# A change to a kernel

A Trainium2 kernel in raw Bass. Each change is traced through the code before it is run; then its result is given, and at the end why.

## The inputs

From the reference program:

~~~python
D_MODEL = 1024
BATCH = 1
SEQ = 512
DEPTH = 1
CHUNK = 64
PLE_DIM = 256
SB_HEADS = 8
SB_HEAD_DIM = 64
SB_WIDTH = SB_HEADS * SB_HEAD_DIM
SGU_GROUPS = 8
SGU_WIDTH = 512
SGU_GROUP_DIM = SGU_WIDTH // SGU_GROUPS
SGU_BLOCK = 128
QBLK = 128
N_EXPERTS = 32
TOP_K = 4
D_EXPERT = 1024
SWIGLU_ALPHA = 1.702
SWIGLU_LIMIT = 7.0
MOE_BLOCK = 128
EPS = 1e-6
SPLITS = (SB_WIDTH, SB_WIDTH, SB_WIDTH, SGU_WIDTH, SGU_WIDTH, D_MODEL, D_MODEL)
IN_COLS = sum(SPLITS)
kernel_name = 'hybrid_stickbreak_sgu_moe_block'
_drawn_inputs = setup_inputs
def setup_inputs(seed: int = 0) -> dict:
    key = jax.random.key(seed)
    ks = jax.random.split(key, 24)
    f32 = jnp.float32
    nrm = lambda k, shape, s: jax.random.normal(k, shape, f32) * s
    gain = lambda k, shape: 1.0 + 0.02 * jax.random.normal(k, shape, f32)
    return {
        'x': jax.random.normal(ks[0], (BATCH, SEQ, D_MODEL), f32),
        'p': jax.random.normal(ks[1], (DEPTH, BATCH, SEQ, PLE_DIM), f32),
        'g_mix': gain(ks[2], (DEPTH, D_MODEL)),
        'w_in': nrm(ks[3], (DEPTH, D_MODEL, IN_COLS), D_MODEL ** -0.5),
        'w_out_a': nrm(ks[4], (DEPTH, SB_WIDTH, D_MODEL), SB_WIDTH ** -0.5),
        'w_out_b': nrm(ks[5], (DEPTH, SGU_WIDTH, D_MODEL), SGU_WIDTH ** -0.5),
        'w_out': nrm(ks[6], (DEPTH, D_MODEL, D_MODEL), D_MODEL ** -0.5),
        'sgu_norm': gain(ks[7], (DEPTH, SGU_WIDTH)),
        'sgu_w': nrm(ks[8], (DEPTH, SGU_GROUPS, SGU_BLOCK, SGU_BLOCK), SGU_BLOCK ** -0.5),
        'sgu_b': 1.0 + 0.02 * jax.random.normal(ks[9], (DEPTH, SGU_GROUPS, SGU_BLOCK), f32),
        'g_moe': gain(ks[10], (DEPTH, D_MODEL)),
        'w_router': nrm(ks[11], (DEPTH, D_MODEL, N_EXPERTS), D_MODEL ** -0.5),
        'b_router': nrm(ks[12], (DEPTH, N_EXPERTS), 0.01),
        'w1': nrm(ks[13], (DEPTH, N_EXPERTS, D_MODEL, 2 * D_EXPERT), D_MODEL ** -0.5),
        'b1': nrm(ks[14], (DEPTH, N_EXPERTS, 2 * D_EXPERT), 0.02),
        'w2': nrm(ks[15], (DEPTH, N_EXPERTS, D_EXPERT, D_MODEL), D_EXPERT ** -0.5),
        'b2': nrm(ks[16], (DEPTH, N_EXPERTS, D_MODEL), 0.02),
        'g_ple': gain(ks[17], (DEPTH, D_MODEL)),
        'w_ple_gate': nrm(ks[18], (DEPTH, D_MODEL, D_MODEL), D_MODEL ** -0.5),
        'w_ple_proj': nrm(ks[19], (DEPTH, PLE_DIM, D_MODEL), PLE_DIM ** -0.5),
        'g_final': gain(ks[20], (D_MODEL,)),
    }
def setup_inputs(seed=0):
    import zlib
    import numpy as np
    out = dict(_drawn_inputs(seed))
    spreads = {}
    factors = {'b1': 6.145, 'b2': 7.048, 'g_ple': 45.33, 'g_final': 8.691}
    for name, (base, spread) in spreads.items():
        noise = np.random.default_rng([zlib.crc32(name.encode()), seed]).standard_normal(out[name].shape)
        drawn = base * np.exp(spread * noise) if base else spread * noise
        out[name] = jnp.asarray(drawn.astype(out[name].dtype))
    for name, factor in factors.items():
        out[name] = (out[name] * factor).astype(out[name].dtype)
    return out
~~~

## The kernel

This version passes the check below. Parts that the changes do not touch are left out, as marked.

~~~python
from contextlib import ExitStack
import concourse.bass as bass
from concourse import mybir
ALU = mybir.AluOpType
ACT = mybir.ActivationFunctionType
F32 = mybir.dt.float32
BF16 = mybir.dt.bfloat16
I32 = mybir.dt.int32
U32 = mybir.dt.uint32
AX_X = mybir.AxisListType.X
P = 128
EPS = 1e-6
SWIGLU_ALPHA = 1.702
SWIGLU_LIMIT = 7.0
TOP_K = 4
SLOTS = 64
SGU_CHUNK = 64
def hybrid_block(nc, x, p, g_mix, w_in, w_out_a, w_out_b, w_out, sgu_norm, sgu_w, sgu_b, g_moe, w_router,
                 b_router, w1, b1, w2, b2, g_ple, w_ple_gate, w_ple_proj, g_final, out, dbg=None):
    T, D = x.shape[1], x.shape[2]
    NT = T // P
    KD = D // P
    WIDTH = w_out_a.shape[1]
    KW = WIDTH // P
    HD = 64
    HP = WIDTH // (2 * HD)
    GROUPS = sgu_w.shape[1]
    E = w_router.shape[2]
    DE = w2.shape[2]
    PLE = p.shape[3]
    KP = PLE // P
    MAX_BLOCKS = (E * (SLOTS - 1) + T * TOP_K) // SLOTS
    NG = MAX_BLOCKS + 1
    ROWS = T + SLOTS
    CH = KD * WIDTH
    assert CH == 4096 and D == 1024 and DE == 1024 and NT == 4 and E == 32
    with ExitStack() as ctx:
        def sb(name, shape, dt=F32):
            return ctx.enter_context(nc.sbuf_tensor(name, shape, dt))
        def sem(name):
            return ctx.enter_context(nc.semaphore(name))
        c_rows = nc.dram_tensor("c_rows", (T, D), F32).ap()
        acc_rows = nc.dram_tensor("acc_rows", (ROWS, D), F32).ap()
        acc_halves = acc_rows.rearrange("r (h n) -> (r h) n", h=2)
        arena = sb("arena", [P, 11 * CH])
        def chunk(i, lo=0, n=CH):
            return arena[:, i * CH + lo:i * CH + lo + n]
        w1_buf = [[arena[:, (2 * e + b) * 2 * CH:(2 * e + b + 1) * 2 * CH].rearrange("p (k n) -> p k n", k=KD)
                   for b in range(2)] for e in range(2)]
        w2lo_buf = [chunk(8 + e).rearrange("p (k n) -> p k n", k=4) for e in range(2)]
        w2hi_buf = chunk(10).rearrange("p (k n) -> p k n", k=4)
        aT = chunk(0).rearrange("p (k t) -> p k t", k=KD)
        gateB = chunk(1).rearrange("p (k t) -> p k t", k=KD)
# ... lines 54 to 97 left out
        gate_tab = sb("gate_tab", [P, NG])
        cum_i = sb("cum_i", [P, E + 1], I32)
        g_idx = sb("g_idx", [SLOTS, 1], I32)
        s_idx = sb("s_idx", [P, 1], I32)
        g_moe_bc = xg
        ATT = (NT + 3 + 2 + 1) * P
# ... lines 104 to 119 left out
        cum_f = sb("cum_f", [P, E + 1])
        base64 = sb("base64", [P, E])
        zeros_e = sb("zeros_e", [P, E])
        posm = sb("posm", [P, NT, E])
        pos = sb("pos", [P, NT * TOP_K])
        pos_i = sb("pos_i", [P, 3, NT * TOP_K], I32)
        pos_f = sb("pos_f", [P, 2, NT * TOP_K])
        tab_t = xT[:, 0:2, :]
        ps = ctx.enter_context(nc.psum_tensor("ps", [P, 8, 512], F32))
        s = {n: sem(n) for n in (
            "x_in", "small_in", "g_bc_in", "wm_in", "bias_in", "x_again", "const_dve", "const_pool", "ident_ok",
            "sq_done", "rms_ok", "sqrt_done", "xn_ok", "xT_tr", "aT_act", "aT_dve", "wm_tr", "wmT_ok",
            "unit_done", "evac_act", "evac_dve", "z_done", "tri_done",
            "abs_ok", "ln_ok", "exp_ok", "sp_ok", "sp_masked", "w_ok", "w_masked",
            "ln_stats", "ln_std", "vs_ok", "ob_ok", "ob_tmp", "merged_ok", "oa_ok",
            "h_ok", "h_sq", "h_var", "h_std", "c_ok", "c_tr", "cT_ok", "logit_done", "c_written", "acc_done",
            "top_ok", "gexp_ok", "mask_ok", "rank_done", "route_ok", "table_done", "tables_ok",
            "dve_step", "act_step", "pool_step", "bias_ok",
            "w2hi_in", "tx_done", "xg_in", "xT_ok", "hA_done", "hB_done", "glu_ok", "sig_ok", "act_ok",
            "tA_done", "actT_ok", "mm2lo_done", "y_done", "y_ok", "y_free", "sel_ok", "moe_step", "tx_turn", "dma_turn",
            "ple_in", "acc_in", "p_tr", "pT_ok", "t_sq", "t_var", "t_std", "hn_ok", "hn_tr", "hnT_act", "hnT_dve",
            "pg_done", "pg_sig", "h2_ok", "f_sq", "f_var", "f_std", "out_ok", "out_written",
        )}
        w1_in = [[sem(f"w1_in_{e}{b}") for b in range(2)] for e in range(2)]
        w2lo_in = [sem(f"w2lo_in_{e}") for e in range(2)]
        ring_in = {c: sem(f"ring_in_{c}") for c in (2, 3, 6, 7)}
        GROUP_BUF = {"q": 2, "k": 3, "v": 6, "vs": 7, "u": 2, "ga0": 3, "ga1": 6, "gb0": 7, "gb1": 2,
                     "woa": 3, "wob": 2, "wo0": 7, "wo1": 6}
        LOAD_ORDER = ["q", "k", "v", "vs", "u", "ga0", "ga1", "gb0", "gb1", "woa", "wo1", "wo0", "wob"]
        COLS = {"q": 0, "k": 1, "v": 2, "u": 3, "vs": 4, "ga0": 5, "ga1": 6, "gb0": 7, "gb1": 8}
        fill = [(g, j) for g in ("vs", "u", "ga0", "ga1", "gb0", "gb1") for j in range(4)]
        units = [(g, j) for g in ("q", "k", "v") for j in range(4)]
        pe_plan = [("unit", u) for u in units]
        PER = len(fill) // HP // 2
        for hp in range(HP):
            pe_plan.append(("z", hp))
            pe_plan += [("unit", u) for u in fill[2 * PER * hp:2 * PER * hp + PER]]
            pe_plan.append(("tri", hp))
            pe_plan += [("unit", u) for u in fill[2 * PER * hp + PER:2 * PER * (hp + 1)]]
            pe_plan.append(("unit", ("out", hp)))
            if hp == 2:
                pe_plan += [("unit", ("sv", j)) for j in range(GROUPS // 2)]
            if hp == 0:
# ... lines 163 to 165 left out
        MIX_UNITS = len(units)
        units += [("wo", j) for j in range(2 * NT)]
        ON_ACT = ("q", "v", "vs", "u", "ga0", "ga1", "gb0", "gb1", "out")
        evac_of, counts = {}, {"evac_act": 0, "evac_dve": 0}
        for u in units:
            e = "evac_act" if u[0] in ON_ACT else "evac_dve"
            counts[e] += 1
            evac_of[u] = (e, counts[e])
        unit_no = {u: i + 1 for i, u in enumerate(units)}
        def unit_bank(u):
            return ps[:, 6 + (unit_no[u] - 1) % 2, :]
# ... lines 177 to 186 left out
        def ring_wait(eng, g):
            eng.wait_ge(ring_in[GROUP_BUF[g]], ring_count[g])
        OFF = {0: 0, 1: 512, 3: 896, 2: 1024}
        w_in_v = w_in[0].rearrange("(k p) n -> p k n", p=P)
        def ring_view(g, k=KD):
            return chunk(GROUP_BUF[g]).rearrange("p (k n) -> p k n", k=k)
        x_v = x[0].rearrange("(t p) d -> p t d", p=P)
        out_v = out[0].rearrange("(t p) d -> p t d", p=P)
        w1_v = w1[0].rearrange("e (k p) n -> p e k n", p=P)
        w2_v = w2[0].rearrange("e (k p) n -> p e k n", p=P)
        wg = w1_buf[0][0]
        wproj = chunk(2, 0, 2048).rearrange("p (k n) -> p k n", k=KP)
        p_sb = chunk(2, 2048, 1024).rearrange("p (t c) -> p t c", t=NT)
# ... lines 200 to 206 left out
        pp = chunk(3, 1024, 1024)
        acc_in = [sem(f"acc_in_{t}") for t in range(NT)]
        block = ctx.enter_context(nc.Block())
        @block.sync
        def _(sp):
            for t in range(NT):
                sp.dma_start(xs[:, t, :], x_v[:, t, :]).then_inc(s["x_in"], 16)
            with nc.allow_non_contiguous_dma(reason="gains by feature on partitions: 20 kB once"):
                sp.dma_start(g_mix_c[:], g_mix[0].rearrange("(k p) -> p k", p=P)).then_inc(s["small_in"], 16)
                sp.dma_start(sgu_g_c[:], sgu_norm[0].rearrange("(k p) -> p k", p=P)).then_inc(s["small_in"], 16)
# ... lines 217 to 223 left out
            def load_group(g):
                if prev_in_buf[g]:
                    sp.wait_ge(s["unit_done"], unit_no[last_unit[prev_in_buf[g]]])
                if g in COLS:
                    src = w_in_v[:, :, COLS[g] * WIDTH:(COLS[g] + 1) * WIDTH]
                elif g in ("woa", "wob"):
                    w = w_out_a if g == "woa" else w_out_b
                    src = w[0].rearrange("(k p) n -> p k n", p=P)
                else:
                    n = int(g[2])
                    src = w_out[0].rearrange("(k p) n -> p k n", p=P)[:, 4 * n:4 * n + 4, :]
                dst = ring_view(g, src.shape[1])
                sp.dma_start(dst, src).then_inc(ring_in[GROUP_BUF[g]], 16)
            for g in LOAD_ORDER[:4]:
                load_group(g)
            sp.dma_start(g_moe_bc[:], g_moe[0:1, :].to_broadcast([P, D])).then_inc(s["g_bc_in"], 16)
            for i in range(3):
                sp.dma_start(bias_f32[32 * i:32 * i + 32, 0:2 * DE], b1[0]).then_inc(s["bias_in"], 16)
                sp.dma_start(bias_f32[32 * i:32 * i + 32, 2 * DE:3 * DE], b2[0]).then_inc(s["bias_in"], 16)
            for g in LOAD_ORDER[4:-1]:
                load_group(g)
            sp.wait_ge(s["unit_done"], unit_no[("out", HP - 1)])
            for t in range(NT):
                sp.dma_start(xs[:, t, :], x_v[:, t, :]).then_inc(s["x_again"], 16)
            load_group(LOAD_ORDER[-1])
            def load_expert(e, par, w1a_free, w1b_free, w2lo_free, w2hi_free):
                w1a_free()
                sp.dma_start(w1_buf[par][0], w1_v[:, e, :, 0:DE]).then_inc(w1_in[par][0], 16)
                w1b_free()
                sp.dma_start(w1_buf[par][1], w1_v[:, e, :, DE:2 * DE]).then_inc(w1_in[par][1], 16)
                w2lo_free()
                sp.dma_start(w2lo_buf[par], w2_v[:, e, 0:4, :]).then_inc(w2lo_in[par], 16)
                w2hi_free()
                sp.dma_start(w2hi_buf, w2_v[:, e, 4:8, :]).then_inc(s["w2hi_in"], 16)
            load_expert(0, 0,
                        lambda: sp.wait_ge(s["merged_ok"], KD),
                        lambda: sp.wait_ge(s["unit_done"], unit_no[("wob", KD - 1)]),
                        lambda: sp.wait_ge(s["unit_done"], unit_no[("wob", KD - 1)]),
                        lambda: sp.wait_ge(s["ob_ok"], GROUPS // 2))
            def h_left():
                sp.wait_ge(s["unit_done"], len(units))
                sp.wait_ge(s["acc_done"], 16 * (NT + 1))
                sp.wait_ge(s["c_ok"], NT)
            cum1 = [None]
            def first_done():
                cum1[0] = sp.value_load(cum_i[0:1, 1:2], min_val=1, max_val=MAX_BLOCKS)
                sp.wait_ge(s["y_done"], cum1[0])
            load_expert(1, 1, h_left, lambda: None,
                        lambda: sp.wait_ge(s["tables_ok"], 1), first_done)
            with sp.Fori(1, E // 2) as i:
                for par in range(2):
                    two_back = sp.value_load(cum_i[0:1, bass.ds(2 * i + par - 1, 1)], min_val=1, max_val=MAX_BLOCKS)
                    one_back = sp.value_load(cum_i[0:1, bass.ds(2 * i + par, 1)], min_val=1, max_val=MAX_BLOCKS)
                    load_expert(2 * i + par, par,
                                lambda: sp.wait_ge(s["hA_done"], two_back),
                                lambda: sp.wait_ge(s["hB_done"], two_back),
                                lambda: sp.wait_ge(s["mm2lo_done"], two_back),
                                lambda: sp.wait_ge(s["y_done"], one_back))
            e30 = sp.value_load(cum_i[0:1, E - 1:E], min_val=1, max_val=MAX_BLOCKS)
            sp.wait_ge(s["hA_done"], e30)
            sp.dma_start(w1_buf[0][0], w_ple_gate[0].rearrange("(k p) n -> p k n", p=P)).then_inc(s["ple_in"], 16)
            sp.wait_ge(s["hB_done"], e30)
            sp.dma_start(wproj, w_ple_proj[0].rearrange("(k p) n -> p k n", p=P)).then_inc(s["ple_in"], 16)
            sp.dma_start(p_sb, p[0, 0].rearrange("(t p) d -> p t d", p=P)).then_inc(s["ple_in"], 16)
            sp.dma_start(gf_bc, g_final.rearrange("(a d) -> a d", a=1).to_broadcast([P, D])).then_inc(s["ple_in"], 16)
            nb = sp.value_load(cum_i[0:1, E:E + 1], min_val=1, max_val=MAX_BLOCKS)
            sp.wait_ge(s["acc_done"], 16 * (NT + 1) + nb * 16)
            for t in range(NT):
                sp.dma_start(hf[:, t, :], acc_rows[t * P:(t + 1) * P, :]).then_inc(acc_in[t], 16)
            for t in range(NT):
                sp.wait_ge(s["out_ok"], t + 1)
                sp.dma_start(out_v[:, t, :], outs_sb[:, t, :]).then_inc(s["out_written"], 16)
            sp.wait_ge(s["out_written"], 16 * NT)
        @block.tensor
        def _(pe):
            def wait_unit_bank(u):
                n = unit_no[u]
                if n > 2:
                    e, c = evac_of[units[n - 3]]
                    pe.wait_ge(s[e], c)
# ... lines 304 to 315 left out
            def product_T(u, w, j, rhs, nk):
                for k in range(nk):
                    last = pe.matmul(unit_bank(u), w[:, k, j * P:(j + 1) * P], rhs[:, k, :],
                                     start=(k == 0), stop=(k == nk - 1))
                return last
            def unit(u):
                g, j = u
                wait_unit_bank(u)
                if g in ("q", "k", "u", "ga0", "ga1", "gb0", "gb1"):
                    if j == 0:
                        ring_wait(pe, g)
                    last = product_T(u, ring_view(g), j, aT, KD)
                elif g in ("v", "vs"):
                    if j == 0:
                        ring_wait(pe, g)
                    w = ring_view(g)
                    for k in range(KD):
                        last = pe.matmul(unit_bank(u), aT[:, k, j * P:(j + 1) * P], w[:, k, :],
                                         start=(k == 0), stop=(k == KD - 1))
                elif g == "out":
                    pe.wait_ge(s["w_masked"], 2 * (j + 1))
                    for t in range(NT):
                        for i in range(2):
                            last = pe.matmul(unit_bank(u)[HD * i:HD * i + HD, t * P:],
                                             v[:, t, (2 * j + i) * HD:(2 * j + i + 1) * HD],
                                             att_e[i][:, OFF[t]:OFF[t] + (NT - t) * P],
                                             start=(t == 0), stop=(t == NT - 1), skip_group_check=True)
                elif g == "sv":
                    pe.wait_ge(s["vs_ok"], NT)
                    pe.wait_ge(s["wmT_ok"], 1)
                    for t in range(NT):
                        for i in range(2):
                            last = pe.matmul(unit_bank(u)[64 * i:64 * i + 64, t * P:(t + 1) * P],
                                             vs[:, t, (2 * j + i) * 64:(2 * j + i + 1) * 64],
                                             wmT[:, 2 * j + i, :], start=True, stop=True, skip_group_check=True)
                elif g == "woa":
                    if j == 0:
                        ring_wait(pe, g)
                        e, c = evac_of[("out", HP - 1)]
                        pe.wait_ge(s[e], c)
                    last = product_T(u, ring_view(g, KW), j, oaT, KW)
                elif g == "wob":
                    if j == 0:
                        ring_wait(pe, g)
                        pe.wait_ge(s["ob_ok"], GROUPS // 2)
                    last = product_T(u, ring_view(g, KW), j, obT, KW)
                else:
                    t, n = j // 2, j % 2
                    if j == 0:
# ... lines 365 to 372 left out
            for kind, a in pe_plan:
                if kind == "unit":
                    unit(a)
                elif kind == "z":
                    e, c = evac_of[("q", a)]
                    pe.wait_ge(s[e], c)
                    e, c = evac_of[("k", a)]
                    pe.wait_ge(s[e], c)
                    if a == 0:
                        pe.wait_ge(s["wmT_ok"], 1)
                    else:
                        pe.wait_ge(s["w_ok"], 2 * a)
                    for t in (0, 1, 3, 2):
                        for i in range(2):
                            z = ps[:, 3 * i:3 * i + 3, :].rearrange("p b n -> p (b n)")
                            last = pe.matmul(z[:, OFF[t]:OFF[t] + (NT - t) * P],
                                             kT[HD * i:HD * i + HD, a, t * P:(t + 1) * P],
                                             qT[HD * i:HD * i + HD, a, t * P:],
                                             start=(t != 3), stop=False, skip_group_check=True)
                    last.then_inc(s["z_done"], 1)
                elif kind == "tri":
                    for i in range(2):
                        pe.wait_ge(s["sp_masked"], 2 * a + i + 1)
                        z = ps[:, 3 * i:3 * i + 3, :].rearrange("p b n -> p (b n)")
                        sp_ = att_s[i]
                        for t in range(NT):
                            for t2 in range(t, NT):
                                n = (NT - t2) * P
                                end = OFF[t] + (NT - t) * P
                                last = pe.matmul(z[:, end - n:end], (tri if t2 == t else neg1)[:, :],
                                                 sp_[:, OFF[t2]:OFF[t2] + n], start=False, stop=(t2 == NT - 1),
                                                 skip_group_check=True)
                        last.then_inc(s["tri_done"], 1)
            def c_transposes(t):
                pe.wait_ge(s["c_ok"], t + 1)
                for k in range(KD):
                    last = pe.transpose(ps[:, k // 4, (k % 4) * P:(k % 4 + 1) * P], xs[:, t, k * P:(k + 1) * P],
                                        ident[:, :])
                last.then_inc(s["c_tr"], 1)
            def logits(t):
                pe.wait_ge(s["cT_ok"], t + 1)
                for k in range(KD):
                    last = pe.matmul(ps[:, 2, t * E:(t + 1) * E], cT[:, k, :], w_router_sb[:, k, :],
                                     start=(k == 0), stop=(k == KD - 1))
                last.then_inc(s["logit_done"], 1)
            def wo(t):
                unit(("wo", 2 * t))
                unit(("wo", 2 * t + 1))
# ... lines 421 to 432 left out
            for t in range(NT):
                for t2 in range(t + 1):
                    pe.matmul(ps[:, 3, t * E:(t + 1) * E], (upper_b if t2 == t else ones_b)[:, :], mask_b[:, t2, :],
                              start=(t2 == 0), stop=(t2 == t))
            for t in range(NT):
                last = pe.matmul(ps[:, 3, NT * E:(NT + 1) * E], ones_b[:, :], mask_b[:, t, :],
                                 start=(t == 0), stop=(t == NT - 1))
            last.then_inc(s["rank_done"], 1)
            pe.wait_ge(s["route_ok"], 1)
            for j in range(NT * TOP_K):
                last = pe.matmul(ps[:, 0, 0:2 * NG], route[:, j, 0:P], route[:, j, P:P + 2 * NG],
                                 start=(j == 0), stop=(j == NT * TOP_K - 1))
            last.then_inc(s["table_done"], 1)
            def x_transposes():
                for k in range(KD):
                    last = pe.transpose(ps[:, 3, k * SLOTS:(k + 1) * SLOTS], xg[0:SLOTS, k * P:(k + 1) * P],
                                        ident[0:SLOTS, 0:SLOTS])
                last.then_inc(s["tx_done"], 1)
            def act_transposes(b):
                for c in range(2):
                    last = pe.transpose(ps[:, 4 + b, c * P:(c + 1) * P], glu[:, b, c * P:(c + 1) * P], ident[:, :])
                last.then_inc(s["tA_done"], 1)
            pe.wait_ge(s["xg_in"], 16)
            x_transposes()
            def experts_block(g, e, par, i):
                pe.wait_ge(s["sel_ok"], e + 1)
                pe.wait_ge(s["xT_ok"], g + 1)
                for b in range(2):
                    pe.wait_ge(w1_in[par][b], 16 * (i + 1))
                    for half in range(2):
                        col = DE * b + 512 * half
                        pe.matmul(ps[64 * half:64 * half + 64, b, :], sel_cur[:, par, :], bias_sb[:, col:col + 512],
                                  start=True, stop=False, skip_group_check=True)
                    for k in range(KD):
                        for half in range(2):
                            last = pe.matmul(ps[64 * half:64 * half + 64, b, :], xT[:, k, :],
                                             w1_buf[par][b][:, k, 512 * half:512 * half + 512],
                                             start=False, stop=(k == KD - 1), skip_group_check=True)
                    last.then_inc(s["hA_done" if b == 0 else "hB_done"], 1)
                pe.wait_ge(s["xg_in"], 16 * g + 32)
                pe.sem_inc(s["tx_turn"], 1)
                x_transposes()
                for b in range(2):
                    pe.wait_ge(s["act_ok"], 2 * g + b + 1)
                    act_transposes(b)
                    pe.wait_ge(s["actT_ok"], 2 * g + b + 1)
                    if b == 0:
                        pe.wait_ge(w2lo_in[par], 16 * (i + 1))
                        pe.wait_ge(s["y_ok"], g + 1)
                        for half in range(2):
                            col = 2 * DE + 512 * half
                            pe.matmul(ps[64 * half:64 * half + 64, 2, :], sel_cur[:, par, :],
                                      bias_sb[:, col:col + 512], start=True, stop=False, skip_group_check=True)
                    else:
                        pe.wait_ge(s["w2hi_in"], 16 * (e + 1))
                    w2 = (w2lo_buf[par], w2hi_buf)[b]
                    for k in range(4):
                        for half in range(2):
                            last = pe.matmul(ps[64 * half:64 * half + 64, 2, :],
                                             actT[:, b, k % 2, 64 * (k // 2):64 * (k // 2) + 64],
                                             w2[:, k, 512 * half:512 * half + 512],
                                             start=False, stop=(b == 1 and k == 3), skip_group_check=True)
                    last.then_inc(s["mm2lo_done" if b == 0 else "y_done"], 1)
            with pe.Fori(0, E // 2) as i:
                for par in range(2):
                    e = 2 * i + par
                    first = pe.value_load(cum_i[0:1, bass.ds(e, 1)], min_val=0, max_val=MAX_BLOCKS)
                    end = pe.value_load(cum_i[0:1, bass.ds(e + 1, 1)], min_val=1, max_val=MAX_BLOCKS)
                    with pe.Fori(first, end) as g:
                        experts_block(g, e, par, i)
            pe.wait_ge(s["ple_in"], 64)
            for k in range(KP):
                for t in range(NT):
                    last = pe.transpose(ps[:, 6 + k, t * P:(t + 1) * P], p_sb[:, t, k * P:(k + 1) * P], ident[:, :])
            last.then_inc(s["p_tr"], 1)
            pe.wait_ge(s["pT_ok"], 1)
            def hn_transposes(t):
                pe.wait_ge(s["hn_ok"], t + 1)
                if t:
                    pe.wait_ge(s["hnT_act"], t)
                    pe.wait_ge(s["hnT_dve"], t)
                for k in range(KD):
                    last = pe.transpose(ps[:, k // 4, (k % 4) * P:(k % 4 + 1) * P], hn[t % 2][:, k * P:(k + 1) * P],
                                        ident[:, :])
                last.then_inc(s["hn_tr"], 1)
            def gate(t):
                if t:
                    pe.wait_ge(s["h2_ok"], t)
# ... lines 521 to 537 left out
        def _(act):
# ... lines 539 to 549 left out
            def evac(u):
# ... lines 551 to 553 left out
                if g == "q":
                    ins = act.activation(qT[:, j, :], bank, ACT.Copy, scale=float(HD) ** -0.5)
                elif g == "v":
                    ins = act.activation(v[:, j, :], bank, ACT.Copy)
                elif g == "out":
                    ins = act.activation(oaT[:, j, :], bank, ACT.Copy)
                elif g == "vs":
                    ins = act.activation(vs[:, j, :], bank, ACT.Gelu_apprx_tanh)
                elif g == "u":
                    ins = act.activation(uT[:, j, :], bank, ACT.Gelu_apprx_tanh)
                else:
                    if g == "gb0" and j == 0:
                        act.wait_ge(s["bias_ok"], 1)
                    dst = gateA if g[1] == "a" else gateB
                    ins = act.activation(dst[:, 4 * int(g[2]) + j, :], bank, ACT.Exp, scale=-1.0)
                ins.then_inc(s["evac_act"], 1)
            for kind, a in pe_plan:
                if kind == "unit" and a[0] in ON_ACT:
                    evac(a)
                elif kind == "z":
                    for i in range(2):
                        z = ps[:, 3 * i:3 * i + 3, :].rearrange("p b n -> p (b n)")
# ... lines 576 to 583 left out
                        act.activation(att_e[i], att_e[i], ACT.Ln, bias=1.0).then_inc(s["ln_ok"], 1)
                elif kind == "tri":
                    for i in range(2):
                        z = ps[:, 3 * i:3 * i + 3, :].rearrange("p b n -> p (b n)")
# ... lines 588 to 592 left out
            def square_h(t):
                act.wait_ge(s["h_ok"], 2 * (t + 1))
                act.activation(ps[:, 4:6, :].rearrange("p b n -> p (b n)"), h[:, t, :], ACT.Square,
                               accum_out=small[:, 20 + t:21 + t]).then_inc(s["h_sq"], 1)
                act.wait_ge(s["h_var"], t + 1)
                act.activation(small[:, 28 + t:29 + t], small[:, 24 + t:25 + t], ACT.Sqrt).then_inc(s["h_std"], 1)
            def cT_copy(t):
                act.wait_ge(s["c_tr"], t + 1)
                act.activation(cT[:, :, :].rearrange("p k t -> p (k t)"), ps[:, 0:2, :].rearrange("p b n -> p (b n)"),
                               ACT.Copy).then_inc(s["cT_ok"], 1)
# ... lines 603 to 615 left out
            def x_copy():
                act.activation(xT[:, :, :].rearrange("p k s -> p (k s)"), ps[:, 3, :], ACT.Copy).then_inc(s["xT_ok"], 1)
            act.wait_ge(s["tx_done"], 1)
            x_copy()
            n_all = act.value_load(cum_i[0:1, E:E + 1], min_val=1, max_val=MAX_BLOCKS)
            with act.Fori(0, n_all) as g:
                for b in range(2):
                    act.wait_ge(s["glu_ok"], 2 * g + b + 1)
                    act.activation(sig[:, b, :], glu[:, b, :], ACT.Sigmoid, scale=SWIGLU_ALPHA).then_inc(s["sig_ok"], 1)
                act.wait_ge(s["tx_done"], g + 2)
                x_copy()
                for b in range(2):
# ... lines 628 to 633 left out
            def square_f(t):
                act.wait_ge(acc_in[t], 16)
                act.activation(ps[:, 4:6, :].rearrange("p b n -> p (b n)"), hf[:, t, :], ACT.Square,
                               accum_out=small[:, 32 + t:33 + t]).then_inc(s["t_sq"], 1)
                act.wait_ge(s["t_var"], t + 1)
                act.activation(small[:, 40 + t:41 + t], small[:, 36 + t:37 + t], ACT.Sqrt).then_inc(s["t_std"], 1)
            def hnT_copy(t):
                act.wait_ge(s["hn_tr"], t + 1)
                for k in range(KD // 2):
                    last = act.activation(hnT[t % 2][:, k, :], ps[:, k // 4, (k % 4) * P:(k % 4 + 1) * P], ACT.Copy,
                                          scale=g_ple_c[:, k:k + 1])
                last.then_inc(s["hnT_act"], 1)
# ... lines 646 to 662 left out
        def _(dve):
            done = [0]
            def link(ins):
                done[0] += 1
                ins.then_inc(s["dve_step"], 1)
                dve.wait_ge(s["dve_step"], done[0])
# ... lines 669 to 678 left out
            for k in range(1, KD, 2):
                dve.tensor_scalar(aT[:, k, :], ps[:, k, :], g_mix_c[:, k:k + 1], None, ALU.mult).then_inc(s["aT_dve"], 1)
            dve.wait_ge(s["wm_tr"], 1)
            link(dve.tensor_copy(wmT[:, :, :].rearrange("p g t -> p (g t)"),
# ... lines 683 to 707 left out
            def sigmoid(u):
                g, j = u
                e, c = evac_of[u]
                dve.wait_ge(s[e], c)
                gt = (gateA if g[1] == "a" else gateB)[:, 4 * int(g[2]) + j, :]
                link(dve.tensor_scalar(gt, gt, 1.0, None, ALU.add))
                link(dve.reciprocal(gt, gt))
            for kind, a in pe_plan:
# ... lines 716 to 719 left out
                elif kind == "unit" and a == ("vs", 3):
                    dve.wait_ge(s["evac_act"], evac_of[a][1])
                    for t in range(NT):
                        link(dve.bn_stats(bn6[:, t, :], vs[:, t, :]))
                        link(dve.bn_aggr(bn2[:, t, :], bn6[:, t, :]))
                    dve.tensor_scalar(small[:, 8:12], bn2[:, :, 1], EPS, None, ALU.add).then_inc(s["ln_stats"], 1)
                elif kind == "ln":
                    dve.wait_ge(s["ln_std"], 1)
# ... lines 728 to 755 left out
            for t in range(NT):
                link(dve.tensor_tensor(lg[:, t, :], ps[:, 2, t * E:(t + 1) * E], b_router_bc[:, :], ALU.add))
                link(dve.max(top_v[:, t, :], lg[:, t, :]))
                link(dve.max_index(top_i[:, t, :], top_v[:, t, :], lg[:, t, :]))
            dve.tensor_scalar(nmax[:, :], top_v[:, :, 0], -1.0, None, ALU.mult).then_inc(s["top_ok"], 1)
            link(dve.tensor_copy(top_f[:, :, :], top_i[:, :, :]))
            dve.wait_ge(s["const_pool"], 1)
# ... lines 763 to 817 left out
            STEPS = 10
            def experts_block(g):
                for b in range(2):
                    hh = ps[:, b, :].rearrange("p (n two) -> p n two", two=2)
                    dve.wait_ge(s["hA_done" if b == 0 else "hB_done"], g + 1)
                    dve.tensor_scalar(glu[:, b, :], hh[:, :, 0], SWIGLU_LIMIT, None, ALU.min).then_inc(s["glu_ok"], 1)
                    dve.tensor_scalar(lin[:, b, :], hh[:, :, 1], SWIGLU_LIMIT, -SWIGLU_LIMIT, ALU.min,
                                      ALU.max).then_inc(s["moe_step"], 1)
                    dve.wait_ge(s["sig_ok"], 2 * g + b + 1)
                    dve.tensor_tensor(glu[:, b, :], glu[:, b, :], sig[:, b, :], ALU.mult).then_inc(s["moe_step"], 1)
                    dve.wait_ge(s["moe_step"], 4 * g + 2 * b + 2)
                    dve.scalar_tensor_tensor(out=glu[:, b, :], in0=lin[:, b, :], scalar=1.0, in1=glu[:, b, :],
                                             op0=ALU.add, op1=ALU.mult).then_inc(s["act_ok"], 1)
                dve.wait_ge(s["y_done"], g + 1)
                dve.wait_ge(s["acc_done"], 16 * g + 16 * (NT + 1))
                dve.tensor_scalar(y_sb[:, :], ps[:, 2, :], gate_tab[:, bass.ds(g, 1)], None,
                                  ALU.mult).then_inc(s["y_ok"], 1)
# ... lines 835 to 844 left out
            def norm_f(t):
                dve.wait_ge(s["t_sq"], t + 1)
                dve.tensor_scalar(small[:, 36 + t:37 + t], small[:, 32 + t:33 + t], 1.0 / D, EPS, ALU.mult,
                                  ALU.add).then_inc(s["t_var"], 1)
                dve.wait_ge(s["t_std"], t + 1)
                link(dve.reciprocal(small[:, 62:63], small[:, 40 + t:41 + t]))
                dve.tensor_scalar(hn[t % 2], hf[:, t, :], small[:, 62:63], None, ALU.mult).then_inc(s["hn_ok"], 1)
            def hnT_copy(t):
                dve.wait_ge(s["hn_tr"], t + 1)
                for k in range(KD // 2, KD):
                    last = dve.tensor_scalar(hnT[t % 2][:, k, :], ps[:, k // 4, (k % 4) * P:(k % 4 + 1) * P],
                                             g_ple_c[:, k:k + 1], None, ALU.mult)
                last.then_inc(s["hnT_dve"], 1)
# ... lines 858 to 877 left out
        def _(pool):
            done = [0]
            def link(ins):
                done[0] += 1
                ins.then_inc(s["pool_step"], 1)
                pool.wait_ge(s["pool_step"], done[0])
            link(pool.memset(ident[:], 0.0))
            pool.affine_select(out=ident[:], in_=ident[:], pattern=[[-1, P]], compare_op=ALU.not_equal, fill=1.0,
                               base=0, channel_multiplier=1).then_inc(s["ident_ok"], 1)
            pool.memset(neg1[:], -1.0)
            pool.memset(tri[:], -1.0)
# ... lines 889 to 891 left out
            link(pool.affine_select(out=tri[:], in_=tri[:], pattern=[[-1, P]], compare_op=ALU.is_ge, fill=0.0,
                                    base=0, channel_multiplier=1))
            link(pool.affine_select(out=upper_b[:], in_=upper_b[:], pattern=[[1, P]], compare_op=ALU.is_gt, fill=0.0,
                                    base=0, channel_multiplier=-1))
            for j in range(3):
                v_ = sel_sb[32 * j:32 * j + 32, :]
                link(pool.affine_select(out=v_, in_=v_, pattern=[[-1, E + 1]], compare_op=ALU.not_equal, fill=1.0,
                                        base=0, channel_multiplier=1))
            link(pool.iota(iota_i[:], pattern=[[1, NG]], base=0, channel_multiplier=0))
            link(pool.iota(pad_i[:, 0:NT], pattern=[[P, NT]], base=1, channel_multiplier=1))
            for half in range(2):
                sl = slice(64 * half, 64 * half + 64)
                link(pool.iota(pad_i[sl, 4:5], pattern=[[1, 1]], base=2 * T + 2, channel_multiplier=2))
                link(pool.iota(pad_i[sl, 5:6], pattern=[[1, 1]], base=half - 2, channel_multiplier=0))
            pool.tensor_copy(tok1_f[:, :], pad_i[:, 0:NT])
            link(pool.tensor_copy(pad_c[:, :], pad_i[:, 4:6]))
# ... lines 908 to 910 left out
            for j in (1, 2):
                for r in range(j, 3):
                    rows = slice(32 * r, 32 * r + 32)
                    link(pool.tensor_tensor(bias_f32[rows, :], bias_f32[rows, :], bias_sb[rows, :], ALU.subtract))
                    link(pool.tensor_copy(bias_sb[rows, :], bias_f32[rows, :]))
            pool.sem_inc(s["bias_ok"], 1)
            pool.dma_start(acc_rows[T:ROWS, :], x[0, 0:SLOTS, :]).then_inc(s["acc_done"], 16)
            def mask_diagonals(a):
                for t in range(NT):
                    d = a[:, OFF[t]:OFF[t] + P]
                    last = pool.affine_select(out=d, in_=d, pattern=[[1, P]], compare_op=ALU.is_gt, fill=0.0,
                                              base=0, channel_multiplier=-1)
                return last
            for hp in range(HP):
                for i in range(2):
                    pool.wait_ge(s["sp_ok"], 2 * hp + i + 1)
                    mask_diagonals(att_s[i]).then_inc(s["sp_masked"], 1)
                for i in range(2):
                    pool.wait_ge(s["w_ok"], 2 * hp + i + 1)
                    mask_diagonals(att_e[i]).then_inc(s["w_masked"], 1)
            for t in range(NT):
                pool.wait_ge(s["h_ok"], 2 * (t + 1))
                pool.dma_start(acc_rows[t * P:(t + 1) * P, :], h[:, t, :]).then_inc(s["acc_done"], 16)
                pool.wait_ge(s["c_ok"], t + 1)
                pool.dma_start(c_rows[t * P:(t + 1) * P, :], xs[:, t, :]).then_inc(s["c_written"], 16)
            def gather():
                pool.indirect_dma_start(out=xg[0:SLOTS, :], out_offset=None, in_=c_rows,
                                        in_offset=bass.IndirectOffsetOnAxis(ap=g_idx[:, 0:1], axis=0),
                                        ).then_inc(s["xg_in"], 16)
            pool.wait_ge(s["tables_ok"], 1)
            link(pool.tensor_copy(g_idx[:, :], tok_idx[0:SLOTS, 0:1]))
            pool.wait_ge(s["c_written"], 16 * NT)
            gather()
            base = done[0]
            n_all = pool.value_load(cum_i[0:1, E:E + 1], min_val=1, max_val=MAX_BLOCKS)
            with pool.Fori(0, n_all) as g:
                pool.wait_ge(s["tx_done"], g + 1)
                pool.tensor_copy(g_idx[:, :], tok_idx[0:SLOTS, bass.ds(g + 1, 1)]).then_inc(s["pool_step"], 1)
                pool.wait_ge(s["pool_step"], 2 * g + base + 1)
                pool.sem_inc(s["dma_turn"], 1)
                gather()
                pool.wait_ge(s["acc_done"], 16 * g + 16 * (NT + 1))
                pool.tensor_copy(s_idx[:, :], dst_idx[:, bass.ds(g, 1)]).then_inc(s["pool_step"], 1)
                pool.wait_ge(s["pool_step"], 2 * g + base + 2)
                pool.wait_ge(s["y_ok"], g + 2)
                pool.sem_inc(s["dma_turn"], 1)
                pool.indirect_dma_start(out=acc_halves, out_offset=bass.IndirectOffsetOnAxis(ap=s_idx[:, 0:1], axis=0),
                                        in_=y_sb[:, :], in_offset=None, compute_op=ALU.add).then_inc(s["acc_done"], 16)
_INS = ["x", "p", "g_mix", "w_in", "w_out_a", "w_out_b", "w_out", "sgu_norm", "sgu_w", "sgu_b", "g_moe", "w_router",
        "b_router", "w1", "b1", "w2", "b2", "g_ple", "w_ple_gate", "w_ple_proj", "g_final"]
def kernel(**inputs):
    import numpy as _np
    import concourse.bacc as _bacc
    from concourse import mybir as _mybir
    from concourse.bass_utils import run_bass_kernel_spmd as _run
    nc = _bacc.Bacc("TRN2", target_bir_lowering=False, num_devices=1)
    arrays, args = {}, []
    for name in _INS:
        a = _np.ascontiguousarray(inputs[name])
        arrays[f"in_{name}_dram"] = a
        args.append(nc.dram_tensor(f"in_{name}_dram", a.shape, _mybir.dt.from_np(a.dtype), kind="ExternalInput").ap())
    shape = inputs["x"].shape
    args.append(nc.dram_tensor("out_0_dram", shape, _mybir.dt.float32, kind="ExternalOutput").ap())
    hybrid_block(nc, *args)
    r = _run(nc, [arrays], core_ids=[0])
    return r.results[0]["out_0_dram"]
~~~

## The check

Each version is built for the chip and then run in the instruction-level simulator with its race detector on. The run must end, and the outputs must be finite and agree with the reference within bounds. A version can fail by a data race, a semaphore race, a deadlock, NaN or inf, wrong values, a read of memory that it has not written, or a refusal by the build. The simulator fills memory that was never written with NaN and refuses most reads of bytes that still belong to an earlier tile.

## Change 1, to the kernel above

~~~diff
--- before.py
+++ after.py
@@ -135,13 +135,13 @@
             "h_ok", "h_sq", "h_var", "h_std", "c_ok", "c_tr", "cT_ok", "logit_done", "c_written", "acc_done",
             "top_ok", "gexp_ok", "mask_ok", "rank_done", "route_ok", "table_done", "tables_ok",
             "dve_step", "act_step", "pool_step", "bias_ok",
-            "w2hi_in", "tx_done", "xg_in", "xT_ok", "hA_done", "hB_done", "glu_ok", "sig_ok", "act_ok",
+            "tx_done", "xg_in", "xT_ok", "hA_done", "hB_done", "glu_ok", "sig_ok", "act_ok",
             "tA_done", "actT_ok", "mm2lo_done", "y_done", "y_ok", "y_free", "sel_ok", "moe_step", "tx_turn", "dma_turn",
             "ple_in", "acc_in", "p_tr", "pT_ok", "t_sq", "t_var", "t_std", "hn_ok", "hn_tr", "hnT_act", "hnT_dve",
             "pg_done", "pg_sig", "h2_ok", "f_sq", "f_var", "f_std", "out_ok", "out_written",
         )}
-        w1_in = [[sem(f"w1_in_{e}{b}") for b in range(2)] for e in range(2)]
-        w2lo_in = [sem(f"w2lo_in_{e}") for e in range(2)]
+        PIECES = 12
+        piece_in = [sem(f"piece_in_{j}") for j in range(4)]
         ring_in = {c: sem(f"ring_in_{c}") for c in (2, 3, 6, 7)}
         GROUP_BUF = {"q": 2, "k": 3, "v": 6, "vs": 7, "u": 2, "ga0": 3, "ga1": 6, "gb0": 7, "gb1": 2,
                      "woa": 3, "wob": 2, "wo0": 7, "wo1": 6}
@@ -246,16 +246,24 @@
             for t in range(NT):
                 sp.dma_start(xs[:, t, :], x_v[:, t, :]).then_inc(s["x_again"], 16)
             load_group(LOAD_ORDER[-1])
-            def load_expert(e, par, w1a_free, w1b_free, w2lo_free, w2hi_free):
-                w1a_free()
-                sp.dma_start(w1_buf[par][0], w1_v[:, e, :, 0:DE]).then_inc(w1_in[par][0], 16)
-                w1b_free()
-                sp.dma_start(w1_buf[par][1], w1_v[:, e, :, DE:2 * DE]).then_inc(w1_in[par][1], 16)
-                w2lo_free()
-                sp.dma_start(w2lo_buf[par], w2_v[:, e, 0:4, :]).then_inc(w2lo_in[par], 16)
-                w2hi_free()
-                sp.dma_start(w2hi_buf, w2_v[:, e, 4:8, :]).then_inc(s["w2hi_in"], 16)
-            load_expert(0, 0,
+            def load_expert(e, par, first, w1a_free, w1b_free, w2lo_free, w2hi_free):
+                free = {0: w1a_free, 4: w1b_free, 8: w2lo_free, 10: w2hi_free}
+                for j in range(PIECES):
+                    if j in free:
+                        free[j]()
+                    if j >= 3:
+                        sp.wait_ge(piece_in[(j - 3) % 4], 16 * (3 * e + (j - 3) // 4 + 1))
+                    elif not first:
+                        sp.wait_ge(piece_in[(j + 1) % 4], 16 * (3 * e))
+                    if j < 8:
+                        k = slice(2 * (j % 4), 2 * (j % 4) + 2)
+                        dst, src = w1_buf[par][j // 4][:, k, :], w1_v[:, e, k, DE * (j // 4):DE * (j // 4 + 1)]
+                    else:
+                        k = 2 * (j % 2)
+                        dst = (w2lo_buf[par] if j < 10 else w2hi_buf)[:, k:k + 2, :]
+                        src = w2_v[:, e, 2 * (j - 8):2 * (j - 8) + 2, :]
+                    sp.dma_start(dst, src).then_inc(piece_in[j % 4], 16)
+            load_expert(0, 0, True,
                         lambda: sp.wait_ge(s["merged_ok"], KD),
                         lambda: sp.wait_ge(s["unit_done"], unit_no[("wob", KD - 1)]),
                         lambda: sp.wait_ge(s["unit_done"], unit_no[("wob", KD - 1)]),
@@ -268,13 +276,13 @@
             def first_done():
                 cum1[0] = sp.value_load(cum_i[0:1, 1:2], min_val=1, max_val=MAX_BLOCKS)
                 sp.wait_ge(s["y_done"], cum1[0])
-            load_expert(1, 1, h_left, lambda: None,
+            load_expert(1, 1, False, h_left, lambda: None,
                         lambda: sp.wait_ge(s["tables_ok"], 1), first_done)
             with sp.Fori(1, E // 2) as i:
                 for par in range(2):
                     two_back = sp.value_load(cum_i[0:1, bass.ds(2 * i + par - 1, 1)], min_val=1, max_val=MAX_BLOCKS)
                     one_back = sp.value_load(cum_i[0:1, bass.ds(2 * i + par, 1)], min_val=1, max_val=MAX_BLOCKS)
-                    load_expert(2 * i + par, par,
+                    load_expert(2 * i + par, par, False,
                                 lambda: sp.wait_ge(s["hA_done"], two_back),
                                 lambda: sp.wait_ge(s["hB_done"], two_back),
                                 lambda: sp.wait_ge(s["mm2lo_done"], two_back),
@@ -454,16 +462,17 @@
                 last.then_inc(s["tA_done"], 1)
             pe.wait_ge(s["xg_in"], 16)
             x_transposes()
-            def experts_block(g, e, par, i):
+            def experts_block(g, e, par):
                 pe.wait_ge(s["sel_ok"], e + 1)
                 pe.wait_ge(s["xT_ok"], g + 1)
                 for b in range(2):
-                    pe.wait_ge(w1_in[par][b], 16 * (i + 1))
                     for half in range(2):
                         col = DE * b + 512 * half
                         pe.matmul(ps[64 * half:64 * half + 64, b, :], sel_cur[:, par, :], bias_sb[:, col:col + 512],
                                   start=True, stop=False, skip_group_check=True)
                     for k in range(KD):
+                        if k % 2 == 0:
+                            pe.wait_ge(piece_in[k // 2], 16 * (3 * e + b + 1))
                         for half in range(2):
                             last = pe.matmul(ps[64 * half:64 * half + 64, b, :], xT[:, k, :],
                                              w1_buf[par][b][:, k, 512 * half:512 * half + 512],
@@ -477,16 +486,15 @@
                     act_transposes(b)
                     pe.wait_ge(s["actT_ok"], 2 * g + b + 1)
                     if b == 0:
-                        pe.wait_ge(w2lo_in[par], 16 * (i + 1))
                         pe.wait_ge(s["y_ok"], g + 1)
                         for half in range(2):
                             col = 2 * DE + 512 * half
                             pe.matmul(ps[64 * half:64 * half + 64, 2, :], sel_cur[:, par, :],
                                       bias_sb[:, col:col + 512], start=True, stop=False, skip_group_check=True)
-                    else:
-                        pe.wait_ge(s["w2hi_in"], 16 * (e + 1))
                     w2 = (w2lo_buf[par], w2hi_buf)[b]
                     for k in range(4):
+                        if k % 2 == 0:
+                            pe.wait_ge(piece_in[2 * b + k // 2], 16 * (3 * e + 3))
                         for half in range(2):
                             last = pe.matmul(ps[64 * half:64 * half + 64, 2, :],
                                              actT[:, b, k % 2, 64 * (k // 2):64 * (k // 2) + 64],
@@ -499,7 +507,7 @@
                     first = pe.value_load(cum_i[0:1, bass.ds(e, 1)], min_val=0, max_val=MAX_BLOCKS)
                     end = pe.value_load(cum_i[0:1, bass.ds(e + 1, 1)], min_val=1, max_val=MAX_BLOCKS)
                     with pe.Fori(first, end) as g:
-                        experts_block(g, e, par, i)
+                        experts_block(g, e, par)
             pe.wait_ge(s["ple_in"], 64)
             for k in range(KP):
                 for t in range(NT):
@@ -942,20 +950,26 @@
             pool.wait_ge(s["c_written"], 16 * NT)
             gather()
             base = done[0]
-            n_all = pool.value_load(cum_i[0:1, E:E + 1], min_val=1, max_val=MAX_BLOCKS)
-            with pool.Fori(0, n_all) as g:
+            def gather_next(g, n):
                 pool.wait_ge(s["tx_done"], g + 1)
                 pool.tensor_copy(g_idx[:, :], tok_idx[0:SLOTS, bass.ds(g + 1, 1)]).then_inc(s["pool_step"], 1)
-                pool.wait_ge(s["pool_step"], 2 * g + base + 1)
+                pool.wait_ge(s["pool_step"], base + n)
                 pool.sem_inc(s["dma_turn"], 1)
                 gather()
+            def scatter(g, n):
                 pool.wait_ge(s["acc_done"], 16 * g + 16 * (NT + 1))
                 pool.tensor_copy(s_idx[:, :], dst_idx[:, bass.ds(g, 1)]).then_inc(s["pool_step"], 1)
-                pool.wait_ge(s["pool_step"], 2 * g + base + 2)
+                pool.wait_ge(s["pool_step"], base + n)
                 pool.wait_ge(s["y_ok"], g + 2)
                 pool.sem_inc(s["dma_turn"], 1)
                 pool.indirect_dma_start(out=acc_halves, out_offset=bass.IndirectOffsetOnAxis(ap=s_idx[:, 0:1], axis=0),
                                         in_=y_sb[:, :], in_offset=None, compute_op=ALU.add).then_inc(s["acc_done"], 16)
+            gather_next(0, 1)
+            n_all = pool.value_load(cum_i[0:1, E:E + 1], min_val=E, max_val=MAX_BLOCKS)
+            with pool.Fori(1, n_all) as g:
+                gather_next(g, 2 * g)
+                scatter(g - 1, 2 * g + 1)
+            scatter(n_all - 1, 2 * n_all)
 _INS = ["x", "p", "g_mix", "w_in", "w_out_a", "w_out_b", "w_out", "sgu_norm", "sgu_w", "sgu_b", "g_moe", "w_router",
         "b_router", "w1", "b1", "w2", "b2", "g_ple", "w_ple_gate", "w_ple_proj", "g_final"]
 def kernel(**inputs):
~~~

### Trace

1. Hunks in order.
- Semaphores: `w2hi_in`, `w1_in`, `w2lo_in` go (7 in all); `piece_in[0..3]` arrive, `PIECES = 12`.
- `load_expert`: four 2 MiB DMAs become twelve two-slice DMAs into `w1_buf`, `w2lo_buf`, `w2hi_buf`, with piece waits between them and a new `first` flag.
- Three call sites pass `first` as True, False, False.
- PE `experts_block`: the waits on the old semaphores go, `piece_in` waits come every second `k`, and `i` is dropped.
- Pool: the loop is rotated into `gather_next(0)`, a loop over `gather_next(g)`, `scatter(g - 1)`, and a last `scatter(n_all - 1)`; `n_all` gets `min_val=E`. It touches `g_idx`, `s_idx`, `xg`, `y_sb`, `pool_step`, `dma_turn`.

2. Do the twelve pieces cover what the four DMAs did? j=0..3 write `w1_buf[par][0]` slices 0:2, 2:4, 4:6, 6:8 from columns 0:1024. j=4..7 write `w1_buf[par][1]` from columns 1024:2048. j=8, 9 write `w2lo_buf` slices 0:2, 2:4 from `w2_v` 0:2, 2:4. j=10, 11 write `w2hi_buf` 0:2, 2:4 from 4:6, 6:8. Each has shape [128, 2, 1024] or `[:, k:k+2, :]` of 1024 columns, equal on both sides. Covered exactly.

3. Can two DMAs in flight share one semaphore, so that a partial count fools a waiter? The Trainium skill's DMA page warns of that. Piece j and piece j-4 share `piece_in[j%4]`. Issuing piece j-1 already waited for piece j-4: `piece_in[(j - 3) % 4]` at `16 * (3 * e + (j - 3) // 4 + 1)`.
- e=0: j=3 waits sem 0 for 16; j=4 waits sem 1 for 16, and piece 0 is already known done before sem 0 is used again. j=11 waits sem 0 for 48 (piece 8).
- e=1: j=0 waits `piece_in[1]` for 48 (piece 9, third increment); j=1 waits sem 2 for 48; j=2 waits sem 3 for 48 (piece 11). j=3 waits sem 0 for 64, which is piece 0 of expert 1. Reuse of sem 0 at j=0 follows piece 8, waited at j=11 of expert 0; reuse of sem 1 at j=1 follows piece 9.
- e=31: the last piece takes sem 3 to 16*96 = 1536.
At most three are in flight and never two on one semaphore.

4. Do PE's waits name the right pieces? For w1, `piece_in[k // 2]` at `16 * (3 * e + b + 1)`: b=0, k=4 wants piece 2, first on sem 2; b=1, k=4 wants piece 6, second on sem 2. For w2, `piece_in[2 * b + k // 2]` at `16 * (3 * e + 3)`: b=0 gives sems 0, 1 (pieces 8, 9); b=1 gives sems 2, 3 (pieces 10, 11). `k` steps 0..3 and waits at 0 and 2, so each slice is read after its wait. A second block of an expert passes at once. Every slice read is covered.

5. Are overwrites still ordered? For experts 2 and up, w1 half 0 waits `hA_done` at `two_back`, half 1 `hB_done`, w2lo `mm2lo_done`, w2hi `y_done` at `one_back`; these sit at j=0, 4, 8, 10, the first piece of each buffer. Increments ride on the last matmul of each stage, and matmuls complete in program order per the Trainium skill's TensorE page. Old writes to the same slice were waited for by PE and by the SP chain. The tail load of `w_ple_gate` into `w1_buf[0][0]` follows expert 30's pieces, completed in expert 31's chain. No race.

6. Could the new SP waits deadlock? They wait only on DMAs already issued. The buffer-free waits keep their former order. Expert 0's w1b and w2lo wait for `wob` work, whose load is issued before `load_expert(0, ...)`. PE on expert e needs pieces 10, 11, gated only by expert e-1's `y_done`. No cycle.

7. The bias matmul now runs before any w1 wait. Is anything it reads or writes left unordered? It writes bank b from `sel_cur` and `bias_sb`. Bank b of the prior block was read by DVE before `act_ok` 2g+b+1, which PE waited for through `act_ok`. For block 0, PE waited `xg_in` 16, which follows Pool's wait on `tables_ok`, so the table in bank 0 is past. `sel_cur` is guarded by `sel_ok`. `bias_sb` was never guarded by a weight DMA: ACT waits `bias_ok` before the first `gb0` evacuation, long upstream of these matmuls. Closed. The w2 bias matmul keeps `y_ok` g+1 for bank 2.

8. Pool counts. `base + 1` after the first copy; g=1: `base+2`, `base+3`; g=30: `base+60`, `base+61`; g=n-1: `base+2n-2`, `base+2n-1`; the last scatter waits `base+2n`. Copies issued number 1+2(n-1)+1 = 2n. They agree, and `dma_turn` still gets 2n increments.

9. Buffers on Pool. `gather_next(g)` waits `tx_done` g+1: `xg` of block g has been transposed, hence gather g landed, so `xg` and `g_idx` are free. PE block g waits `xg_in` 16g+32, the gather of block g+1, just issued. `scatter(g - 1)` waits `acc_done` 16(g-1)+80, so scatter g-2 landed before `s_idx` changes, then `y_ok` g+1, the value the old loop used for block g-1. DVE writes `y_sb` for block g only after `acc_done` 16g+80, scatter g-1. The two index copies follow waits on their own completions before the DMA.

10. Does the rotation deadlock? For g=1, Pool needs `tx_done` 2, which PE gives in block 0 after hB and gather 1, issued by `gather_next(0)`. Then scatter 0 needs `y_ok` 2 from DVE's block 0, which needs `acc_done` 80 and `y_done` 1. PE block 1 needs gather 2, issued before scatter 0. DVE block 1 needs scatter 0, issued without waiting on block 1. Last: PE block n-1 needs 16(n+1) in `xg_in`: n+1 gathers are issued. The final scatter needs `y_ok` n+1, given by block n-1. No cycle.

11. Bounds and `min_val=E`. Blocks hold 64 slots and there are 512*4 = 2048 assignments, so the sum of ceilings is at least 32. The assertion holds for any routing. The maximum is 4064//64 = 63: `tok_idx` column 63 of NG=64 and `dst_idx` column 62 are inside. In the loop g-1 starts at 0. `n_all - 1` spans 31..62.

12. Legality. Each piece sends two 4 KiB rows per partition, spread over 128 partitions; the descriptor limit of 65,535 per engine is remote. SP and PE compute more register expressions for waits; the Trainium skill does not say how many registers are available. Three fewer semaphores are used.

13. The left-out lines (DVE 835 to 844, ACT 628 to 633) may name `dma_turn` or `pool_step`; the printed totals do not change. The riskiest new access is a PE read of a w1 slice under a semaphore shared by three pieces per expert; the SP wait on piece j-3, which implies j-4, closes it. The forecast is a pass, with residual doubt on register use and on unseen lines.

Verdict before the run: it passes the check (chance of passing: 88 in 100).

### Result

The version passed the check.

## Why change 1 passed

A near version deadlocked:

~~~text
DeadlockException: Deadlock detected!
simulate(): machine quiescent with 8 timeline(s) still parked — deadlock:
  Core 0: PL waits for an instruction of its own.
  The program has branches, so an instruction said to be still to come may never run.
  Core 0: PL is stuck at I-2958 (EventSemaphore, just before kernel.py:945): pool_step (Sem156) is 24 and must be >= 25. PL I-2948 (TensorCopy, kernel.py:955) adds 1 on each pass of its loop, and PL is stuck in that loop at I-2958; 2 more instructions would add to it.
[cut]
~~~

From that version to this one:

~~~diff
--- before.py
+++ after.py
@@ -951,8 +951,8 @@
             gather()
             base = done[0]
-            def gather_next(g):
+            def gather_next(g, n):
                 pool.wait_ge(s["tx_done"], g + 1)
                 pool.tensor_copy(g_idx[:, :], tok_idx[0:SLOTS, bass.ds(g + 1, 1)]).then_inc(s["pool_step"], 1)
-                pool.wait_ge(s["pool_step"], 2 * g + base + 1)
+                pool.wait_ge(s["pool_step"], base + n)
                 pool.sem_inc(s["dma_turn"], 1)
                 gather()
@@ -965,9 +965,9 @@
                 pool.indirect_dma_start(out=acc_halves, out_offset=bass.IndirectOffsetOnAxis(ap=s_idx[:, 0:1], axis=0),
                                         in_=y_sb[:, :], in_offset=None, compute_op=ALU.add).then_inc(s["acc_done"], 16)
-            gather_next(0)
+            gather_next(0, 1)
             n_all = pool.value_load(cum_i[0:1, E:E + 1], min_val=E, max_val=MAX_BLOCKS)
             with pool.Fori(1, n_all) as g:
-                gather_next(g)
-                scatter(g - 1, 2 * g + 2)
+                gather_next(g, 2 * g)
+                scatter(g - 1, 2 * g + 1)
             scatter(n_all - 1, 2 * n_all)
 _INS = ["x", "p", "g_mix", "w_in", "w_out_a", "w_out_b", "w_out", "sgu_norm", "sgu_w", "sgu_b", "g_moe", "w_router",
~~~

The place most easily broken is the Pool count. `gather_next(0, 1)` is peeled off and each loop trip now holds one gather copy and one scatter copy. Copies on `pool_step` after `base` are: peeled gather 1, then on trip g gather 2g and scatter 2g+1, and the last scatter 2n with n = `n_all`. The lines `gather_next(g, 2 * g)`, `scatter(g - 1, 2 * g + 1)` and `scatter(n_all - 1, 2 * n_all)` ask for exactly these, through `pool.wait_ge(s["pool_step"], base + n)`.

The near version kept `2 * g + base + 1` in `gather_next`, which fitted the unrotated loop. On trip 1 the second copy brings the count to base+2 while the wait asks base+3. The message says 24 against 25, so base is 22 (inferred; some Pool lines are left out). The next increment, the scatter copy, stands behind that wait on Pool, so it never comes. Its `scatter(g - 1, 2 * g + 2)` was one too high as well, but was never reached.

The rule comes from the code: a wait on a semaphore that only its own engine increments may ask only for increments already issued ahead of it on that queue. The weight pieces hold because each issue after expert 0's first three first waits for the piece three before it, so no two in flight share a semaphore, as the Trainium skill's DMA page advises.

On a chip. No chip run of this version is shown, and a pass in the simulator leaves that open.

The trace in hindsight. The forecast was right. Step 8 decided it: its counts base+2, base+3, up to base+2n recount correctly.

Step 1 is false: "four 2 MiB DMAs". The two `w1_buf` loads are 128 × 8 × 1024 × 4 bytes = 4 MiB each; only the two w2 loads are 2 MiB.

Step 6 is false: "gated only by expert e-1's `y_done`". For expert 0 it is `ob_ok`, and pieces 10 and 11 also stand behind the earlier free waits and `piece_in` waits. No cycle follows.

Step 7 is false for b=1: "before any w1 wait". That bias matmul follows the four piece waits of b=0.

Steps 9 and 10 rest partly on a left-out initial `y_ok`. The pass settles step 12's register doubt for the build, and step 13's unseen lines for the simulator.

To carry over. When a loop with semaphore counts is rotated or partly peeled, renumber every increment from the peeled one through trips 1, middle and last, and compare each with the wait behind it on the same queue.
